# A change to a kernel

A Trainium2 kernel in raw Bass. Each change is traced through the code before it is run; then its result is given, and at the end why.

## The inputs

From the reference program:

~~~python
D_MODEL = 2048
BATCH = 1
SEQ = 128
DEPTH = 1
DEC_BATCH = 1
DEC_SEQ = 512
PAST_LEN = 128
GRID_W = 64
RET_HEADS = 8
RET_DK = 128
RET_DV = 128
D_RET = RET_HEADS * RET_DV
HG_HEADS = 8
HG_DK = 128
HG_DV = 128
D_HG = HG_HEADS * HG_DV
D_MIX = D_RET + D_HG
N_IN_PARTS = 9
D_IN = N_IN_PARTS * 1024
CHUNK = 64
ROPE_BASE = 10000.0
EPS = 1e-6
kernel_name = 'bidir_retention_hgrn2_hybrid_step'
F32 = jnp.float32
_drawn_inputs = setup_inputs
def setup_inputs(seed: int = 0) -> dict:
    key = jax.random.key(seed)
    ks = jax.random.split(key, 20)
    nrm = jax.random.normal
    state_ret_shape = (DEC_BATCH, DEPTH, RET_HEADS, RET_DK, RET_DV)
    state_hg_shape = (DEC_BATCH, DEPTH, HG_HEADS, HG_DK, HG_DV)
    base_decay = jnp.log(2.0 ** (-5.0 - jnp.arange(RET_HEADS, dtype=F32)))
    return {
        'x_prompt': nrm(ks[0], (BATCH, SEQ, D_MODEL), F32),
        'x_sample': nrm(ks[1], (DEC_BATCH, DEC_SEQ, D_MODEL), F32),
        'state_ret_fwd': nrm(ks[2], state_ret_shape, F32),
        'state_ret_bwd': nrm(ks[3], state_ret_shape, F32),
        'state_hgrn_fwd': nrm(ks[4], state_hg_shape, F32),
        'state_hgrn_bwd': nrm(ks[5], state_hg_shape, F32),
        'c': nrm(ks[6], (DEC_BATCH, D_MODEL), F32),
        'c_ctx': nrm(ks[7], (D_MODEL,), F32),
        'norm_w': 1.0 + 0.02 * nrm(ks[8], (DEPTH, D_MODEL), F32),
        'w_ada': 0.5 * D_MODEL ** -0.5 * nrm(ks[9], (DEPTH, D_MODEL, 3 * D_MODEL), F32),
        'b_ada': 0.02 * nrm(ks[10], (DEPTH, 3 * D_MODEL), F32),
        'w_in': D_MODEL ** -0.5 * nrm(ks[11], (DEPTH, D_MODEL, D_IN), F32),
        'ret_decay': base_decay[None, None, :] + 0.1 * nrm(ks[12], (DEPTH, 2, RET_HEADS), F32),
        'hg_lower_bounds': 0.1 * nrm(ks[13], (2, DEPTH + 1, D_HG), F32),
        'hg_norm_w': 1.0 + 0.02 * nrm(ks[14], (DEPTH, HG_DV), F32),
        'w_out': D_MIX ** -0.5 * nrm(ks[15], (DEPTH, D_MIX, D_MODEL), F32),
        'final_norm_w': 1.0 + 0.02 * nrm(ks[16], (D_MODEL,), F32),
    }
def setup_inputs(seed=0):
    import zlib
    import numpy as np
    out = dict(_drawn_inputs(seed))
    spreads = {}
    factors = {'state_hgrn_fwd': 5.947, 'state_hgrn_bwd': 6.983, 'hg_norm_w': 8.0, 'final_norm_w': 2.905}
    for name, (base, spread) in spreads.items():
        noise = np.random.default_rng([zlib.crc32(name.encode()), seed]).standard_normal(out[name].shape)
        drawn = base * np.exp(spread * noise) if base else spread * noise
        out[name] = __import__('jax').numpy.asarray(drawn.astype(out[name].dtype))
    for name, factor in factors.items():
        out[name] = (out[name] * factor).astype(out[name].dtype)
    return out
~~~

## The kernel

This version passes the check below. Parts that the changes do not touch are left out, as marked.

~~~python
from contextlib import ExitStack
import concourse.bass as bass
from concourse import mybir
P = 128
D_MODEL = 2048
KT = D_MODEL // P
CTX, LAT = 128, 512
T = CTX + LAT
TILES = T // P
HALF = T // 2
HEADS = 8
PARTS = 9
HEAD_COLS = HEADS * P
CHUNKS = 2 * PARTS
KC = KT // 2
CHUNK_COLS = KC * P
WIDE = 512
WK = CHUNK_COLS // WIDE
WCHUNKS = KT // WK
EARLY = 3
QUAD = P // 4
ADA_GROUPS = 2
ADA_COLS = D_MODEL // ADA_GROUPS
# ... lines 24 to 32 stand in the diff
LEVELS = 7
PRODUCTS = LEVELS + 1
DK_SCALE = float(P) ** -0.5
# ... lines 36 to 55 left out
def layer(nc, x_prompt, x_sample, s_ret_f, s_ret_b, s_hg_f, s_hg_b, c, c_ctx, norm_w, w_ada, b_ada,
# ... lines 57 to 59 left out
    with ctx:
        def sb(name, shape, dt=F32):
            return ctx.enter_context(nc.sbuf_tensor(name, shape, dt))
        class Signal:
            def __init__(self, name, each=1):
                self.sem, self.each = ctx.enter_context(nc.semaphore(name)), each
            def at(self, h, k=None):
                return self.each * h + (self.each if k is None else k)
        def due(signal, h, k=None):
            value = signal.at(h, k)
            return not isinstance(value, int) or value > 0
# ... lines 71 to 78 left out
        ps = ctx.enter_context(nc.psum_tensor("ps", [P, 8, 512], F32))
# ... lines 80 to 100 left out
        rq, rk, rvT = cols(T), cols(T), cols(T)
        rtok = cols(T).rearrange("p (t d) -> p t d", d=P)
        rsg = cols(T)
# ... lines 104 to 114 left out
        hq = cols(T)
# ... lines 116 to 118 left out
        KL = cols(2 * T).rearrange("p (s n) -> p s n", s=2)
# ... lines 120 to 188 left out
        wt_hi, wt_lo, wt_used = Signal("wt_hi", CHUNKS), Signal("wt_lo", CHUNKS), Signal("wt_used", CHUNKS)
        r_q, r_k, r_v, r_eg = Signal("r_q"), Signal("r_k"), Signal("r_v"), Signal("r_eg")
        r_silu = Signal("r_silu", 4)
# ... lines 192 to 200 left out
        h_q, h_ez, h_v = Signal("h_q"), Signal("h_ez", 2), Signal("h_v")
# ... lines 202 to 225 left out
        A, BB, C, DD = 4, 5, 6, 7
        w_ada_v = w_ada[0].rearrange("(p k) (s n) -> p k s n", k=KT, s=3)
        w_in_v = w_in[0].rearrange("(k p) n -> p k n", p=P)
        w_out_v = w_out[0].rearrange("(k p) n -> p k n", p=P)
        def tile_cols(t):
# ... lines 231 to 236 stand in the diff
            return ap.rearrange("p (t n) -> p t n", n=P)
        def blocks(ap, level):
            return ap.rearrange("p (b n) -> p b n", n=P >> level)
        def evac_order(nb):
            return [3, 4, 0, 1, 2] if nb == 1 else [0, 1, 2, 3, 4]
        def out_bank(nb, t):
            return ((0, 1, 2, 3, BB), (A, C, DD, 0, 1))[nb % 2][t]
        def ctx_scores(h, level):
            return ps[:, BB if h is not None or level == 0 else DD, 0:P]
        def ctx_sums(h):
            return ps[:, BB, 0:P] if h is not None else ps[:, DD, P:2 * P]
# ... lines 248 to 254 stand in the diff
        @block.sync
        def _(sp):
            def load_ada(c):
                group, k = c // KT, c % KT
                if c >= ADA_SLOTS:
                    sp.wait_ge(a_used.sem, a_used.at(c - ADA_SLOTS))
                sp.dma_start(ada_raw[:, c % ADA_SLOTS, :].rearrange("p (s n) -> p s n", s=2),
                             w_ada_v[:, k, 0:2, group * ADA_COLS:(group + 1) * ADA_COLS]).then_inc(a_landed[c % ADA_SLOTS].sem, 16)
            def load_gate(k):
# ... lines 264 to 266 left out
                else:
                    sp.wait_ge(a_used.sem, a_used.at(ADA_CHUNKS - GATE_SLOTS + slot))
                sp.dma_start(gate_raw[:, slot, :], w_ada_v[:, k, 2, :]).then_inc(g_landed[slot].sem, 16)
            sp.dma_start(c_raw[:, 0, :], c_ctx.rearrange("(p k) -> p k", k=KT)).then_inc(c_in.sem, 16)
            sp.dma_start(c_raw[:, 1, :], c[0].rearrange("(p k) -> p k", k=KT)).then_inc(c_in.sem, 16)
# ... lines 272 to 274 left out
            sp.dma_start(lgr, ret_decay.rearrange("l s h -> l (s h)").broadcast_to([P, 2 * HEADS])).then_inc(small_in.sem, 16)
            sp.dma_start(hnw, hg_norm_w.rearrange("l p -> p l")).then_inc(small_in.sem, 16)
            sp.dma_start(con[:, 0:NSTART], consts[:, 0:NSTART]).then_inc(con_start.sem, 16)
# ... lines 278 to 284 stand in the diff
                sp.dma_start(gate_row[g * QUAD:g * QUAD + 2, :],
                             b_ada[0:1, 2 * D_MODEL + g * WIDE:2 * D_MODEL + (g + 1) * WIDE].broadcast_to([2, WIDE])).then_inc(g_bias.sem, 16)
            def load(h, n):
                if n < 3:
                    if not (isinstance(h, int) and h == 0):
                        if due(wt_lo, h - 1, CHUNKS + n - 2):
                            sp.wait_ge(wt_lo.sem, wt_lo.at(h - 1, CHUNKS + n - 2))
# ... lines 292 to 298 stand in the diff
            def store_states(h, new_f, new_b, buf, ready, stored):
                sp.wait_ge(ready.sem, ready.at(h))
                for s, new in enumerate((new_f, new_b)):
                    sp.dma_start(new[0, 0, bass.ds(h, 1)].rearrange("h d v -> (h d) v"), buf[:, s, :]).then_inc(stored.sem, 16)
            def items(n, h, prev):
                if n == 2 and prev is None:
                    sp.dma_start(con[:, NSTART:NCONST], consts[:, NSTART:NCONST]).then_inc(con_in.sem, 16)
                if prev is None and n >= 1:
                    for k in gate_chunks(n - 1):
                        load_gate(k)
                if n == 14 and prev is None:
# ... lines 310 to 312 left out
                if n == 4 and prev is not None:
                    store_states(prev, n_ret_f, n_ret_b, rst, r_state, r_state_stored)
# ... lines 315 to 321 stand in the diff
                        sp.dma_start(rS0[:, s, :], old[0, 0, bass.ds(h, 1)].rearrange("h d v -> (h d) v")).then_inc(r_S0.sem, 16)
                if n == 8 and prev is not None:
                    store_states(prev, n_hg_f, n_hg_b, hst, h_state, h_state_stored)
                if n == 9 and h is not None:
                    sp.wait_ge(r_k.sem, r_k.at(h))
                    if prev is not None:
                        sp.wait_ge(r_stored.sem, r_stored.at(prev))
                    for src, dst in ((rq, rope_q), (rk, rope_k)):
                        for p in range(0, P, ROTARY):
                            q = p ^ ROTARY
                            sp.dma_start(dst[p:p + ROTARY, :], src[q:q + ROTARY, P:T]).then_inc(swapped.sem, 16)
                if n == 17 and prev is not None:
                    sp.wait_ge(h_out.sem, h_out.at(prev))
                    sp.dma_start(o_dram[bass.ds(prev + HEADS, 1)].rearrange("h d t -> (h d) t"), hr).then_inc(h_stored.sem, 16)
                if n == 17 and h is not None:
                    if due(pe_ho, h - 1):
                        sp.wait_ge(pe_ho.sem, pe_ho.at(h - 1))
                    if prev is None:
                        sp.wait_ge(g_used.sem, g_used.at(KT - 1))
                    for s, old, at in ((0, s_hg_f, 0), (1, s_hg_b, 3)):
# ... lines 342 to 349 stand in the diff
                head(h, h - 1)
            last = HEADS - 1
# ... lines 352 to 363 left out
            def load_w_out(m):
                nb, j = min(m // WCHUNKS, OUT_BLOCKS - 1), m % WCHUNKS
                if m < 2:
                    sp.wait_ge(wt_lo.sem, wt_lo.at(last))
# ... lines 368 to 413 left out
        def _(act):
            act.preload_act_table_set("natural_log_exp_and_others")
            act.wait_ge(c_in.sem, c_in.at(1))
            act.activation(c_sig, c_raw, ACT.Exp, scale=-1.0).then_inc(c_exp.sem, 1)
# ... lines 418 to 425 left out
            act.activation(lgt, lgr, ACT.Exp).then_inc(lg_act.sem, 1)
# ... lines 427 to 429 left out
            act.activation(rstd, rstd, ACT.Exp, scale=-0.5).then_inc(rstd_act.sem, 1)
# ... lines 431 to 433 left out
            act.activation(lbT, lbT, ACT.Exp).then_inc(lg_act.sem, 1)
            act.wait_ge(lg_steps.sem, lg_steps.at(0, 15))
            act.activation(kdec, kdec, ACT.Exp).then_inc(lg_act.sem, 1)
            for k in range(0, KT, 2):
                bank = 2 + 2 * (k % 3)
                act.wait_ge(x_tr.sem, x_tr.at(k))
                act.activation(x_in[:, 1:TILES, tile_cols(k)], tiles(ps[:, bank, :]), ACT.Copy)
                act.activation(x_in[:, 0, tile_cols(k)], ps[:, bank + 1, 0:P], ACT.Copy).then_inc(x_evac[0].sem, 1)
            def high_input(k):
                act.wait_ge(h_mod.sem, h_mod.at(k))
                act.activation(tiles(hT_hi[:, k, :]), x_in[:, :, tile_cols(k)], ACT.Copy).then_inc(h_hi.sem, 1)
            for k in range(ADA_K):
                high_input(k)
            def split(h, n):
                act.wait_ge(landed[n % 3].sem, landed[n % 3].at(h, 16 * (n // 3 + 1)))
                if n >= 2:
                    if due(wt_used, h, n - 1):
                        act.wait_ge(wt_used.sem, wt_used.at(h, n - 1))
                elif not (isinstance(h, int) and h == 0):
                    if due(wt_used, h - 1, CHUNKS + n - 1):
# ... lines 454 to 460 stand in the diff
                act.activation(halves(graw), proj(8), ACT.Copy).then_inc(h_graw.sem, 1)
            def items(n, h, prev):
                if prev is not None:
                    if n == 0:
                        act.wait_ge(pe_rss.sem, pe_rss.at(prev))
                        act.activation(rr[:, P:T], ps[:, C, :], ACT.Ln, scale=1.0 / P, bias=eps_col)
                        act.activation(rr[:, 0:P], ps[:, DD, 0:P], ACT.Ln, scale=1.0 / P, bias=eps_col).then_inc(r_rms.sem, 1)
                        act.wait_ge(r_rms.sem, r_rms.at(prev, 1))
                        act.activation(rr, rr, ACT.Exp, scale=-0.5).then_inc(r_rms.sem, 1)
# ... lines 470 to 472 left out
                        act.activation(hsg, graw, ACT.Exp, scale=-1.0).then_inc(h_eg.sem, 1)
                    if n == 1:
# ... lines 475 to 477 left out
                        act.activation(htok[:, 1:TILES, :], tiles(ps[:, A, :]), ACT.Copy)
                        act.activation(htok[:, 0, :], ps[:, BB, 0:P], ACT.Copy).then_inc(h_tok.sem, 1)
                    if n == 2:
                        act.wait_ge(pe_hkl.sem, pe_hkl.at(prev))
                        act.activation(kltok[:, 0:4, :], tiles(ps[:, C, :]), ACT.Copy)
                        act.activation(kltok[:, 4:8, :], tiles(ps[:, DD, :]), ACT.Copy).then_inc(h_kltok.sem, 1)
                    if n == 3:
# ... lines 485 to 487 left out
                        act.activation(hst[:, 0, :], ps[:, C, 0:P], ACT.Copy)
                        act.activation(hst[:, 1, :], ps[:, DD, 0:P], ACT.Copy).then_inc(h_state.sem, 1)
                    if 1 <= n <= LEVELS:
# ... lines 491 to 494 left out
                        act.activation(x, x, ACT.Exp).then_inc(xe.sem, 1)
                    if n == 11:
                        act.wait_ge(pe_ho.sem, pe_ho.at(prev))
                        act.activation(hsq[:, P:T], ps[:, C, :], ACT.Square)
                        act.activation(hsq[:, 0:P], ps[:, DD, 0:P], ACT.Square).then_inc(h_sq.sem, 1)
                    if n == 12:
                        act.wait_ge(pe_hss.sem, pe_hss.at(prev))
                        act.activation(hr[:, P:T], ps[:, A, :], ACT.Ln, scale=1.0 / P, bias=eps_col)
                        act.activation(hr[:, 0:P], ctx_sums(h), ACT.Ln, scale=1.0 / P, bias=eps_col).then_inc(h_rms.sem, 1)
                        act.wait_ge(h_rms.sem, h_rms.at(prev, 1))
# ... lines 505 to 531 stand in the diff
                    if due(pe_ho, h - 1):
                        act.wait_ge(pe_ho.sem, pe_ho.at(h - 1))
                    act.activation(halves(F[:, s, :]), proj(5 + s), ACT.Exp, scale=-1.0).then_inc(h_ez.sem, 1)
                if n == 16:
# ... lines 536 to 538 left out
                    act.activation(halves(hvT), proj(7), ACT.Copy).then_inc(h_v.sem, 1)
                if n == 13:
                    if prev is None:
                        act.wait_ge(con_in.sem, con_in.at(0))
                    act.wait_ge(strip_x.sem, strip_x.at(h, 3))
                    act.activation(strip, strip, ACT.Exp).then_inc(strip_e.sem, 1)
                    if due(h_silu, h - 1):
                        act.wait_ge(h_silu.sem, h_silu.at(h - 1))
                    for s in range(2):
                        col = bass.ds(s * HEADS + h, 1)
                        i = act.activation(rqd[:, s, :], rel[:, REL - LAT:REL], ACT.Exp, bias=dbias[:, col],
                                           scale=(lg if s == 0 else nlg)[:, col])
                    i.then_inc(r_dec.sem, 1)
                if n == 14:
                    act.wait_ge(pe_rtok.sem, pe_rtok.at(h))
                    act.activation(rtok[:, 1:TILES, :], tiles(ps[:, C, :]), ACT.Copy)
                    act.activation(rtok[:, 0, :], ps[:, DD, 0:P], ACT.Copy).then_inc(r_tok.sem, 1)
# ... lines 556 to 562 left out
                if n == 17:
                    act.wait_ge(pe_ro.sem, pe_ro.at(h))
                    act.activation(rsq[:, P:T], ps[:, A, :], ACT.Square)
                    act.activation(rsq[:, 0:P], ps[:, BB, 0:P], ACT.Square).then_inc(r_sq.sem, 1)
                    if due(r_state_stored, h - 1):
                        act.wait_ge(r_state_stored.sem, r_state_stored.at(h - 1))
                    act.activation(rst, ps[:, DD, 0:2 * P].rearrange("p (s n) -> p s n", s=2), ACT.Copy).then_inc(r_state.sem, 1)
                    act.wait_ge(h_scan.sem, h_scan.at(h))
                    act.activation(F, B, ACT.Exp).then_inc(h_eb.sem, 1)
                    act.wait_ge(h_klx.sem, h_klx.at(h))
                    act.activation(KL, KL, ACT.Exp).then_inc(h_ekl.sem, 1)
            def head(h, prev):
                for n in range(CHUNKS):
# ... lines 576 to 582 stand in the diff
                        if prev is not None:
                            items(CHUNKS - 1, prev, None)
                    else:
# ... lines 586 to 592 left out
            def split_o(kt):
# ... lines 594 to 599 left out
                if kt == 0:
                    act.wait_ge(wt_used.sem, wt_used.at(last))
                act.activation(hT_hi[:, kt, :], src, ACT.Copy).then_inc(o_hi.sem, 1)
            def split_w(m):
# ... lines 604 to 607 left out
                act.activation(w_hi[:, m % 2, :], raw[:, m % 2, :], ACT.Copy).then_inc(d_hi.sem, 1)
# ... lines 609 to 623 left out
            def last_norm(group, tokens):
# ... lines 625 to 627 left out
                act.activation(rstd_o[:, tokens], rstd_o[:, tokens], ACT.Exp, scale=-0.5).then_inc(fin_act.sem, 1)
            def finish_left(t):
# ... lines 630 to 632 left out
                act.activation(x, x, ACT.Copy, scale=rstd_o[:, t:t + 1]).then_inc(y_left[1].sem, 1)
# ... lines 634 to 649 left out
        def _(dve):
# ... lines 651 to 717 left out
            for k in range(1, KT, 2):
                bank = 2 + 2 * (k % 3)
                dve.wait_ge(x_tr.sem, x_tr.at(k))
                v.tensor_copy(x_in[:, 1:TILES, tile_cols(k)], tiles(ps[:, bank, :]))
                v.tensor_copy(x_in[:, 0, tile_cols(k)], ps[:, bank + 1, 0:P]).then_inc(x_evac[1].sem, 1)
# ... lines 723 to 726 left out
            def modulation(group):
                ks = slice(group * ADA_K, (group + 1) * ADA_K)
                dve.wait_ge(a_used.sem, a_used.at(group * KT + KT - 1))
                v.tensor_copy(mod_row, ps[:, ADA_BANKS[group], :]).then_inc(row_out.sem, 1)
                dve.wait_ge(row_tr.sem, row_tr.at(group))
                cols_of = ps[:, ADA_BANKS[group], :].rearrange("p (j s q m) -> p s q j m", j=4, s=2, q=2)
                for w in range(2):
                    i = v.tensor_tensor(mods[:, w, :, ks].rearrange("p s (q j) -> p s q j", q=2), cols_of[:, :, :, :, w],
                                        bias_cols[:, :, ks].rearrange("p s (q j) -> p s q j", q=2), ALU.add)
                mod_step(i)
                for w in range(2):
                    i = v.scalar_tensor_tensor(out=mods[:, w, 1, ks], in0=mods[:, w, 1, ks], scalar=1.0, in1=nw[:, ks],
                                               op0=ALU.add, op1=ALU.mult)
                mod_step(i)
# ... lines 741 to 760 left out
            def split(h, n):
                dve.wait_ge(wt_hi.sem, wt_hi.at(h, n + 1))
                v.tensor_tensor(w_lo[:, n % 2, :], raw[:, n % 3, :], w_hi[:, n % 2, :].bitcast(F32),
                                ALU.subtract).then_inc(wt_lo.sem, 1)
            def reciprocal_half(buf, half, signal):
                part = buf[:, half * HALF:(half + 1) * HALF]
                v.reciprocal(part, part).then_inc(signal.sem, 1)
            def items(n, h, prev):
                if prev is not None:
                    if n == 0:
                        dve.wait_ge(r_rms.sem, r_rms.at(prev, 2))
                        v.tensor_tensor(rr[:, P:T], ps[:, A, :], rr[:, P:T], ALU.mult)
                        v.tensor_tensor(rr[:, 0:P], ps[:, BB, 0:P], rr[:, 0:P], ALU.mult).then_inc(r_out.sem, 1)
                        dve.wait_ge(r_out.sem, r_out.at(prev, 1))
                        dve.wait_ge(r_silu.sem, r_silu.at(prev))
                        v.tensor_tensor(rr, rr, rsg, ALU.mult).then_inc(r_out.sem, 1)
# ... lines 777 to 792 left out
                    if 1 <= n <= LEVELS:
                        level = n - 1
                        half = P >> (level + 1)
# ... lines 796 to 802 left out
                        v.tensor_tensor(x[:, :, 0:half], bb[:, :, 0:half],
                                        bb[:, :, half:half + 1].broadcast_to([P, nblk, half]), ALU.subtract).then_inc(xq.sem, 1)
                        dve.wait_ge(xe.sem, xe.at(prev, level + 1))
                        v.tensor_tensor(buf, buf, hq, ALU.mult).then_inc(lq.sem, 1)
                    if n == 3:
# ... lines 808 to 811 left out
                        for i in range(3):
                            v.scalar_tensor_tensor(out=S[:, 0, i + 1, :], in0=S[:, 0, i, :], scalar=dec[:, 0, i + 1:i + 2],
                                                   in1=ps[:, C, tile_cols(i + 1)], op0=ALU.mult, op1=ALU.add)
                            v.scalar_tensor_tensor(out=S[:, 1, 2 - i, :], in0=S[:, 1, 3 - i, :], scalar=dec[:, 1, 4 - i:5 - i],
                                                   in1=ps[:, DD, tile_cols(3 - i)], op0=ALU.mult, op1=ALU.add).then_inc(h_S.sem, 1)
                            dve.wait_ge(h_S.sem, h_S.at(prev, i + 1))
                    if 3 <= n < 3 + PRODUCTS:
# ... lines 819 to 826 left out
                        if level == 0:
                            if due(pe_ho, prev - 1):
                                dve.wait_ge(pe_ho.sem, pe_ho.at(prev - 1))
                            v.tensor_copy(out, tiles(ps[:, A, :]))
                            v.tensor_copy(hsT[:, 0:P], ctx_scores(h, level)).then_inc(h_sT.sem, 1)
                        else:
                            dve.wait_ge(h_sT.sem, placed)
                            v.copy_predicated(out, mask(level).unsqueeze(1).broadcast_to([P, TILES - 1, P]), tiles(ps[:, A, :]))
                            v.copy_predicated(hsT[:, 0:P], mask(level), ctx_scores(h, level)).then_inc(h_sT.sem, 1)
                    if n == 12:
                        dve.wait_ge(h_rms.sem, h_rms.at(prev, 2))
                        v.scalar_tensor_tensor(out=hr[:, P:T], in0=ps[:, C, :], scalar=hnw, in1=hr[:, P:T], op0=ALU.mult, op1=ALU.mult)
                        v.scalar_tensor_tensor(out=hr[:, 0:P], in0=ps[:, DD, 0:P], scalar=hnw, in1=hr[:, 0:P],
                                               op0=ALU.mult, op1=ALU.mult).then_inc(h_out.sem, 1)
                        dve.wait_ge(h_out.sem, h_out.at(prev, 1))
# ... lines 842 to 860 stand in the diff
                        dve.wait_ge(con_in.sem, con_in.at(0))
                    if due(r_sT, h - 1):
# ... lines 863 to 869 left out
                if n == 13:
# ... lines 871 to 875 left out
                    v.tensor_tensor(rq[:, P:T], rq[:, P:T], rope_q, ALU.add)
                    v.tensor_tensor(rk[:, P:T], rk[:, P:T], rope_k, ALU.add).then_inc(roped.sem, 1)
# ... lines 878 to 897 left out
                if n == 15 or n == 16:
# ... lines 899 to 901 left out
                    for jt in range(2 * (n - 15), 2 * (n - 15) + 2):
                        dve.wait_ge(pe_rs.sem, pe_rs.at(h, jt + 1))
                        off = REL - LAT - jt * P
                        v.tensor_tensor(sT[:, jt * LAT:(jt + 1) * LAT], ps[:, A + jt % 2, :], strip[:, off:off + LAT],
                                        ALU.mult).then_inc(r_sT.sem, 1)
                    if n == 16:
                        dve.wait_ge(pe_rs.sem, pe_rs.at(h, 5))
                        v.tensor_tensor(sT[:, 4 * LAT:4 * LAT + P], ps[:, C, 0:P], strip[:, REL - LAT:REL - LAT + P],
# ... lines 910 to 913 left out
                if n == 17:
# ... lines 915 to 919 left out
                    bf, bb = tiles(B[:, 0, :]), tiles(B[:, 1, :])
                    v.tensor_tensor(tiles(KL[:, 0, :]), bf[:, :, P - 1:P].broadcast_to([P, TILES, P]), bf, ALU.subtract)
# ... lines 922 to 930 stand in the diff
                            items(CHUNKS - 1, prev, None)
                    else:
# ... lines 933 to 1029 left out
        def _(pool):
            g = nc.gpsimd
            def items(n, h, prev):
                if prev is not None:
# ... lines 1034 to 1036 left out
                    if 1 <= n <= LEVELS:
                        level = n - 1
                        half = P >> (level + 1)
# ... lines 1040 to 1059 left out
                if n == 13:
# ... lines 1061 to 1064 left out
                    g.tensor_tensor(rk[:, P:T], rk[:, P:T], cos, ALU.mult).then_inc(rope_cos.sem, 1)
# ... lines 1066 to 1093 left out
        def _(pe):
            mm = nc.tensor.matmul
            pe.wait_ge(cs_ready.sem, cs_ready.at(0))
            def ada_chunk(c):
                group, k, slot = c // KT, c % KT, c % ADA_SLOTS
                pe.wait_ge(a_landed[slot].sem, a_landed[slot].at(c // ADA_SLOTS))
                for g in range(4):
                    i = mm(ps[g * QUAD:(g + 1) * QUAD, ADA_BANKS[group], :], cs[:, k, :], ada_raw[:, slot, g * WIDE:(g + 1) * WIDE],
                           start=k == 0, stop=k == KT - 1)
                i.then_inc(a_used.sem, 1)
            def modulation_columns(group):
                pe.wait_ge(row_out.sem, row_out.at(group))
                for j in range(4):
                    i = nc.tensor.transpose(ps[:, ADA_BANKS[group], tile_cols(j)], mod_row[:, tile_cols(j)], ident)
                i.then_inc(row_tr.sem, 1)
            def input_columns(k):
                bank = 2 + 2 * (k % 3)
# ... lines 1111 to 1115 left out
                for t in range(1, TILES):
                    nc.tensor.transpose(ps[:, bank, tile_cols(t - 1)], x_in[:, t, tile_cols(k)], ident)
                nc.tensor.transpose(ps[:, bank + 1, 0:P], x_in[:, 0, tile_cols(k)], ident).then_inc(x_tr.sem, 1)
            for c_ in range(4):
                ada_chunk(c_)
# ... lines 1121 to 1123 left out
            for c_ in range(4, KT):
                ada_chunk(c_)
                if c_ >= 8:
                    for k in range(2 * (c_ - 8), 2 * (c_ - 8) + 2):
# ... lines 1128 to 1136 stand in the diff
                for g in range(4):
                    i = mm(ps[g * QUAD:(g + 1) * QUAD, DD, :], cs[:, k, :], gate_raw[:, slot, g * WIDE:(g + 1) * WIDE],
                           start=k == 0, stop=k == KT - 1)
# ... lines 1140 to 1163 stand in the diff
                        pe.wait_ge(h_v.sem, h_v.at(prev))
                        pe.wait_ge(r_out.sem, r_out.at(prev, 1))
                        for t in range(1, TILES):
                            nc.tensor.transpose(ps[:, A, tile_cols(t - 1)], hvT[:, tile_cols(t)], ident)
                        nc.tensor.transpose(ps[:, BB, 0:P], hvT[:, 0:P], ident).then_inc(pe_htok.sem, 1)
                    if n == 1:
                        pe.wait_ge(h_kl.sem, h_kl.at(prev))
                        for i, t in enumerate((0, 1, 2, 3)):
                            nc.tensor.transpose(ps[:, C, tile_cols(i)], KL[:, 0, tile_cols(t)], ident)
                        for i, t in enumerate((0, 2, 3, 4)):
                            ins = nc.tensor.transpose(ps[:, DD, tile_cols(i)], KL[:, 1, tile_cols(t)], ident)
                        ins.then_inc(pe_hkl.sem, 1)
                    if n == 2:
                        pe.wait_ge(h_kltok.sem, h_kltok.at(prev))
                        pe.wait_ge(h_tok.sem, h_tok.at(prev))
                        for i, t in enumerate((0, 1, 2, 3)):
                            mm(ps[:, C, tile_cols(i)], kltok[:, i, :], htok[:, t, :], start=True, stop=True)
                        for i, t in enumerate((0, 2, 3, 4)):
                            ins = mm(ps[:, DD, tile_cols(i)], kltok[:, 4 + i, :], htok[:, t, :], start=True, stop=True)
                        ins.then_inc(pe_hu.sem, 1)
                    if 2 <= n < 2 + PRODUCTS:
# ... lines 1185 to 1200 left out
                        mm(ctx_scores(h, level), XE[:, b, 1, 0:P], q[:, 0:P], start=True, stop=True).then_inc(pe_level.sem, 1)
                    if n == 10:
# ... lines 1203 to 1206 left out
                        for t in range(1, TILES):
                            out = ps[:, C, tile_cols(t - 1)]
                            mm(out, htok[:, t, :], hsT[:, tile_cols(t)], start=True, stop=False)
                            mm(out, S[:, 0, t - 1, :], F[:, 0, tile_cols(t)], start=False, stop=False)
                            mm(out, S[:, 1, t - 1, :], F[:, 1, tile_cols(t)], start=False, stop=True)
                        mm(ps[:, DD, 0:P], htok[:, 0, :], hsT[:, 0:P], start=True, stop=True).then_inc(pe_ho.sem, 1)
                    if n == 11:
                        pe.wait_ge(h_sq.sem, h_sq.at(prev))
                        mm(ps[:, A, :], ones, hsq[:, P:T], start=True, stop=True)
                        mm(ctx_sums(h), ones, hsq[:, 0:P], start=True, stop=True).then_inc(pe_hss.sem, 1)
                if h is None:
                    return
                if n == 13:
# ... lines 1220 to 1225 stand in the diff
                        nc.tensor.transpose(ps[:, C, tile_cols(t - 1)], rvT[:, tile_cols(t)], ident)
                    nc.tensor.transpose(ps[:, DD, 0:P], rvT[:, 0:P], ident)
                    nc.tensor.transpose(ps[:, DD, P:2 * P], rk[:, 0:P], ident).then_inc(pe_rtok.sem, 1)
# ... lines 1229 to 1231 left out
                if n == 14 or n == 15:
                    pe.wait_ge(roped.sem, roped.at(h))
                    for jt in range(2 * (n - 14), 2 * (n - 14) + 2):
# ... lines 1235 to 1237 left out
                        mm(ps[:, A + jt % 2, :], rk[:, tile_cols(1 + jt)], rq[:, P:T], start=True, stop=True).then_inc(pe_rs.sem, 1)
                    if n == 15:
                        pe.wait_ge(r_tok.sem, r_tok.at(h))
                        mm(ps[:, C, 0:P], rk[:, 0:P], rq[:, 0:P], start=True, stop=True).then_inc(pe_rs.sem, 1)
                if n == 16:
# ... lines 1243 to 1245 left out
                    for jt in range(4):
                        mm(ps[:, A, :], rtok[:, 1 + jt, :], sT[:, jt * LAT:(jt + 1) * LAT], start=jt == 0, stop=False)
                    for s in range(2):
                        mm(ps[:, A, :], rS0[:, s, :], rqd[:, s, :], start=False, stop=s == 1)
                    mm(ps[:, BB, 0:P], rtok[:, 0, :], sT[:, 4 * LAT:4 * LAT + P], start=True, stop=True)
                    for s in range(2):
                        ins = mm(ps[:, DD, tile_cols(s)], kts[:, s, :], rtok[:, 0, :], start=True, stop=True)
                    ins.then_inc(pe_ro.sem, 1)
                if n == 17:
                    if prev is None:
                        pe.wait_ge(con_in.sem, con_in.at(0))
                    pe.wait_ge(r_sq.sem, r_sq.at(h))
                    pe.wait_ge(r_state.sem, r_state.at(h))
                    mm(ps[:, C, :], ones, rsq[:, P:T], start=True, stop=True)
# ... lines 1260 to 1270 stand in the diff
                head(h, h - 1)
            last = HEADS - 1
            def out_tile(nb, j, kk, t):
                m, k = nb * WCHUNKS + j, j * WK + kk
                w = slice(kk * WIDE, (kk + 1) * WIDE)
                out = ps[:, out_bank(nb, t), :]
                mm(out, hT_hi[:, k, tile_cols(t)], w_hi[:, m % 2, w], start=k == 0, stop=False)
                mm(out, hT_hi[:, k, tile_cols(t)], w_lo[:, m % 2, w], start=False, stop=False)
                return mm(out, hT_lo[:, k, tile_cols(t)], w_hi[:, m % 2, w], start=False, stop=k == KT - 1)
            def first_block(j, kk, tokens=range(TILES)):
                pe.wait_ge(d_lo.sem, d_lo.at(0, j + 1))
                pe.wait_ge(o_lo.sem, o_lo.at(WK * j + kk))
                if j == 0 and kk == 0:
                    pe.wait_ge(h_graw.sem, h_graw.at(last))
                    pe.wait_ge(h_v.sem, h_v.at(last))
                for t in tokens:
                    i = out_tile(0, j, kk, t)
# ... lines 1288 to 1338 left out
            for half, tokens in enumerate((range(EARLY), range(EARLY, TILES))):
                for j in range(WCHUNKS):
                    pe.wait_ge(d_lo.sem, d_lo.at(OUT_BLOCKS - 1 + half, j + 1))
# ... lines 1342 to 1392 left out
~~~

## The check

Each version is built for the chip and then run in the instruction-level simulator with its race detector on. The run must end, and the outputs must be finite and agree with the reference within bounds. A version can fail by a data race, a semaphore race, a deadlock, NaN or inf, wrong values, a read of memory that it has not written, or a refusal by the build. The simulator fills memory that was never written with NaN and refuses most reads of bytes that still belong to an earlier tile.

## Change 1, to the kernel above

~~~diff
--- before.py
+++ after.py
@@ -24,9 +24,10 @@
 ADA_K = KT // ADA_GROUPS
 ADA_CHUNKS = ADA_GROUPS * KT
 ADA_SLOTS = 4
-ADA_BANKS = (0, 6)
+ADA_BANKS = (0, 7)
+AHEAD = 5
 GATE_SLOTS = 3
-GATE_STEPS = 12
+GATE_STEPS = range(AHEAD, 13)
 VECS = 4 * 8 + 3 * KT
 OUT_BLOCKS = D_MODEL // WIDE
 OUT_CHUNKS = (OUT_BLOCKS + 1) * WCHUNKS
@@ -231,6 +232,20 @@
             return slice(t * P, (t + 1) * P)
         def proj(i):
             return ps[:, 2 * (i % 2):2 * (i % 2) + 2, 0:HALF]
+        def first_head(h):
+            return isinstance(h, int) and h == 0
+        def ahead(h, i):
+            return first_head(h) and i < AHEAD - 1
+        def ahead_parts(i):
+            return ps[:, (2, 3, A, C)[i], :], ps[:, BB, tile_cols(i)]
+        def order(h, n):
+            if first_head(h) and n < 2 * AHEAD:
+                return n % AHEAD, n // AHEAD
+            return n // 2, n % 2
+        def used_by(h, i):
+            return 2 * AHEAD - 1 if ahead(h, i) else 2 * i + 2
+        def moved_at(h, i):
+            return 2 * AHEAD - 1 if ahead(h, i) else 2 * i + 2
         def halves(ap):
             return ap.rearrange("p (s n) -> p s n", s=2)
         def tiles(ap):
@@ -248,7 +263,8 @@
         def low_by(k):
             return k % 2
         def gate_chunks(n):
-            return range(n * KT // GATE_STEPS, (n + 1) * KT // GATE_STEPS) if n < GATE_STEPS else range(0)
+            each = KT // len(GATE_STEPS)
+            return range((n - AHEAD) * each, (n - AHEAD + 1) * each) if n in GATE_STEPS else range(0)
         def split_at(n):
             return (n - 2,) if 2 <= n < 2 + WCHUNKS else ()
         block = ctx.enter_context(nc.Block())
@@ -278,7 +294,7 @@
             sp.dma_start(vec_in[0:4 * HEADS, :], hg_lower.rearrange("s l (h d) -> (s l h) d", d=P)).then_inc(vec_landed.sem, 16)
             sp.dma_start(vec_in[4 * HEADS:4 * HEADS + 2 * KT, :], b_ada[0, 0:2 * D_MODEL].rearrange("(r d) -> r d", d=P)).then_inc(vec_landed.sem, 16)
             sp.dma_start(vec_in[4 * HEADS + 2 * KT:VECS, :], norm_w[0].rearrange("(r d) -> r d", d=P)).then_inc(vec_landed.sem, 16)
-            for c_ in range(ADA_CHUNKS):
+            for c_ in range(KT):
                 load_ada(c_)
             sp.wait_ge(g_clear.sem, g_clear.at(0))
             for g in range(4):
@@ -292,7 +308,7 @@
                 else:
                     if due(wt_lo, h, n - 2):
                         sp.wait_ge(wt_lo.sem, wt_lo.at(h, n - 2))
-                i, half = n // 2, n % 2
+                i, half = order(h, n)
                 sp.dma_start(raw[:, n % 3, :].rearrange("p (k n) -> p k n", k=KC),
                              w_in_v[:, half * KC:(half + 1) * KC, bass.ds(i * HEAD_COLS + h * P, P)]
                              ).then_inc(landed[n % 3].sem, 16)
@@ -315,7 +331,9 @@
                 if n == 6 and prev is not None:
                     sp.wait_ge(r_out.sem, r_out.at(prev))
                     sp.dma_start(o_dram[bass.ds(prev, 1)].rearrange("h d t -> (h d) t"), rr).then_inc(r_stored.sem, 16)
-                if n == 6 and h is not None:
+                if h is not None and n == (8 if first_head(h) else 6):
+                    if first_head(h):
+                        sp.wait_ge(wt_used.sem, wt_used.at(0, AHEAD + 1))
                     if due(pe_ro, h - 1):
                         sp.wait_ge(pe_ro.sem, pe_ro.at(h - 1))
                     for s, old in enumerate((s_ret_f, s_ret_b)):
@@ -342,8 +360,18 @@
                         sp.dma_start(S[:, s, at, :], old[0, 0, bass.ds(h, 1)].rearrange("h d v -> (h d) v")).then_inc(h_S0.sem, 16)
             def head(h, prev):
                 for n in range(CHUNKS):
-                    load(h, n)
+                    if not first_head(h) or n > AHEAD:
+                        load(h, n)
                     items(n, h, prev)
+            for n in range(3):
+                load(0, n)
+            for c_ in range(KT, ADA_CHUNKS):
+                load_ada(c_)
+                if c_ == KT + 7:
+                    load(0, 3)
+                if c_ == KT + 11:
+                    load(0, 4)
+            load(0, AHEAD)
             head(0, None)
             head(1, 0)
             with sp.Fori(2, HEADS) as h:
@@ -454,7 +482,13 @@
                         act.wait_ge(wt_used.sem, wt_used.at(h - 1, CHUNKS + n - 1))
                 act.activation(w_hi[:, n % 2, :], raw[:, n % 3, :], ACT.Copy).then_inc(wt_hi.sem, 1)
             def projected(h, i):
-                act.wait_ge(wt_used.sem, wt_used.at(h, 2 * i + 2))
+                act.wait_ge(wt_used.sem, wt_used.at(h, used_by(h, i)))
+            def part_out(h, i, dst, func, **how):
+                if ahead(h, i):
+                    lat, context = ahead_parts(i)
+                    act.activation(dst[:, P:T], lat, func, **how)
+                    return act.activation(dst[:, 0:P], context, func, **how)
+                return act.activation(halves(dst), proj(i), func, **how)
             def gate_columns(prev):
                 projected(prev, 8)
                 act.wait_ge(pe_ro.sem, pe_ro.at(prev))
@@ -505,27 +539,27 @@
                         act.activation(hr, hr, ACT.Exp, scale=-0.5).then_inc(h_rms.sem, 1)
                 if h is None:
                     return
-                if n == 2:
+                if n == moved_at(h, 0):
                     projected(h, 0)
                     if due(pe_ro, h - 1):
                         act.wait_ge(pe_ro.sem, pe_ro.at(h - 1))
-                    act.activation(halves(rq), proj(0), ACT.Copy).then_inc(r_q.sem, 1)
-                if n == 4:
+                    part_out(h, 0, rq, ACT.Copy).then_inc(r_q.sem, 1)
+                if n == moved_at(h, 1):
                     projected(h, 1)
-                    act.activation(halves(rk), proj(1), ACT.Copy, scale=DK_SCALE).then_inc(r_k.sem, 1)
-                if n == 6:
+                    part_out(h, 1, rk, ACT.Copy, scale=DK_SCALE).then_inc(r_k.sem, 1)
+                if n == moved_at(h, 2):
                     projected(h, 2)
-                    act.activation(halves(rvT), proj(2), ACT.Copy).then_inc(r_v.sem, 1)
-                if n == 8:
+                    part_out(h, 2, rvT, ACT.Copy).then_inc(r_v.sem, 1)
+                if n == moved_at(h, 3):
                     projected(h, 3)
                     if due(r_out, h - 1):
                         act.wait_ge(r_out.sem, r_out.at(h - 1))
-                    act.activation(halves(rsg), proj(3), ACT.Exp, scale=-1.0).then_inc(r_eg.sem, 1)
-                if n == 10:
+                    part_out(h, 3, rsg, ACT.Exp, scale=-1.0).then_inc(r_eg.sem, 1)
+                if n == moved_at(h, 4):
                     projected(h, 4)
                     if due(pe_level, h - 1):
                         act.wait_ge(pe_level.sem, pe_level.at(h - 1))
-                    act.activation(halves(hq), proj(4), ACT.Copy).then_inc(h_q.sem, 1)
+                    part_out(h, 4, hq, ACT.Copy).then_inc(h_q.sem, 1)
                 if n == 12 or n == 14:
                     s = (n - 12) // 2
                     projected(h, 5 + s)
@@ -576,7 +610,7 @@
                     if prev is not None and n == 1:
                         gate_columns(prev)
                     split(h, n)
-                    if prev is None and n == 1:
+                    if prev is None and n == AHEAD:
                         for k in range(ADA_K, KT):
                             high_input(k)
                     if n == 0:
@@ -842,19 +876,24 @@
                         v.tensor_tensor(hr, hr, hsg, ALU.mult).then_inc(h_out.sem, 1)
                 if h is None:
                     return
-                if n == GATE_STEPS and prev is None:
+                if n == GATE_STEPS[-1] and prev is None:
                     dve.wait_ge(g_used.sem, g_used.at(KT - 1))
                     dve.wait_ge(g_bias.sem, g_bias.at(0))
                     v.tensor_tensor(gate_row, ps[:, DD, :], gate_row, ALU.add).then_inc(gate_ready.sem, 1)
-                if n == 8:
+                if n == moved_at(h, 3):
                     dve.wait_ge(r_eg.sem, r_eg.at(h))
                     v.tensor_scalar(rsg, rsg, 1.0, None, ALU.add).then_inc(r_silu.sem, 1)
                     dve.wait_ge(r_silu.sem, r_silu.at(h, 1))
                     reciprocal_half(rsg, 0, r_silu)
-                if n == 9:
+                if n == moved_at(h, 3) + 1:
                     reciprocal_half(rsg, 1, r_silu)
                     dve.wait_ge(r_silu.sem, r_silu.at(h, 3))
-                    v.tensor_tensor(halves(rsg), halves(rsg), proj(3), ALU.mult).then_inc(r_silu.sem, 1)
+                    if ahead(h, 3):
+                        lat, context = ahead_parts(3)
+                        v.tensor_tensor(rsg[:, P:T], rsg[:, P:T], lat, ALU.mult)
+                        v.tensor_tensor(rsg[:, 0:P], rsg[:, 0:P], context, ALU.mult).then_inc(r_silu.sem, 1)
+                    else:
+                        v.tensor_tensor(halves(rsg), halves(rsg), proj(3), ALU.mult).then_inc(r_silu.sem, 1)
                 if n == 12:
                     tmp = sT[:, 0:REL]
                     if prev is None:
@@ -922,9 +961,10 @@
                     v.tensor_tensor(tiles(KL[:, 1, :]), bb[:, :, 0:1].broadcast_to([P, TILES, P]), bb, ALU.subtract).then_inc(h_klx.sem, 1)
             def head(h, prev):
                 for n in range(CHUNKS):
+                    if prev is None and n == AHEAD:
+                        modulation(1)
                     split(h, n)
-                    if prev is None and n == 1:
-                        modulation(1)
+                    if prev is None and n == AHEAD:
                         inputs(1)
                     if n == 0:
                         if prev is not None:
@@ -1128,9 +1168,6 @@
                         input_columns(k)
             modulation_columns(0)
             pe.wait_ge(x_evac[0].sem, x_evac[0].at(KT // 2 - 1))
-            for c_ in range(KT, 2 * KT):
-                ada_chunk(c_)
-            modulation_columns(1)
             def gate_chunk(k):
                 slot = k % GATE_SLOTS
                 pe.wait_ge(g_landed[slot].sem, g_landed[slot].at(k // GATE_SLOTS))
@@ -1140,24 +1177,33 @@
                 i.then_inc(g_used.sem, 1)
             freed = {0: (h_graw, 1, None), 1: (h_v, 1, None), 2: (r_q, 0, None), 3: (r_k, 0, None), 4: (r_v, 0, None),
                      5: (r_silu, 0, 4), 6: (h_q, 0, None), 7: (h_ez, 0, 1), 8: (h_ez, 0, 2)}
-            def chunk(h, n):
-                i, half = n // 2, n % 2
-                pe.wait_ge(wt_lo.sem, wt_lo.at(h, n + 1))
-                if half == 0:
-                    signal, back, k = freed[i]
-                    if due(signal, h - back, k):
-                        pe.wait_ge(signal.sem, signal.at(h - back, k))
-                out = [ps[:, 2 * (i % 2) + s, 0:HALF] for s in range(2)]
-                for kk in range(KC):
+            def chunk(h, n, pieces=1, piece=0):
+                i, half = order(h, n)
+                if piece == 0:
+                    pe.wait_ge(wt_lo.sem, wt_lo.at(h, n + 1))
+                    if half == 0 and not ahead(h, i):
+                        if first_head(h) and i == 5:
+                            pe.wait_ge(r_k.sem, r_k.at(0))
+                        signal, back, k = freed[i]
+                        if due(signal, h - back, k):
+                            pe.wait_ge(signal.sem, signal.at(h - back, k))
+                if ahead(h, i):
+                    lat, context = ahead_parts(i)
+                    out = ((lat, slice(P, T)), (context, slice(0, P)))
+                else:
+                    out = [(ps[:, 2 * (i % 2) + s, 0:HALF], slice(s * HALF, (s + 1) * HALF)) for s in range(2)]
+                for kk in range(piece * KC // pieces, (piece + 1) * KC // pieces):
                     k = half * KC + kk
                     w = slice(kk * P, (kk + 1) * P)
-                    if isinstance(h, int) and h == 0 and n < 2:
+                    if first_head(h) and n in (0, AHEAD):
                         pe.wait_ge(h_lo[low_by(k)].sem, h_lo[low_by(k)].at(k // 2))
                     for step, (wt, x) in enumerate(((w_hi, hT_hi), (w_hi, hT_lo), (w_lo, hT_hi))):
-                        for s in range(2):
-                            ins = mm(out[s], wt[:, n % 2, w], x[:, k, s * HALF:(s + 1) * HALF],
-                                     start=k == 0 and step == 0, stop=k == KT - 1 and step == 2)
-                ins.then_inc(wt_used.sem, 1)
+                        for bank, cols_of in out:
+                            first = k == 0 and step == 0 and not (ahead(h, i) and i > 0 and cols_of.start == 0)
+                            ins = mm(bank, wt[:, n % 2, w], x[:, k, cols_of],
+                                     start=first, stop=k == KT - 1 and step == 2)
+                if piece == pieces - 1:
+                    ins.then_inc(wt_used.sem, 1)
             def stage(n, h, prev):
                 if prev is not None:
                     if n == 0:
@@ -1220,6 +1266,7 @@
                     pe.wait_ge(r_v.sem, r_v.at(h))
                     if prev is None:
                         pe.wait_ge(gate_ready.sem, gate_ready.at(0))
+                        pe.wait_ge(r_silu.sem, r_silu.at(0))
                     if due(h_out, h - 1, 1):
                         pe.wait_ge(h_out.sem, h_out.at(h - 1, 1))
                     for t in range(1, TILES):
@@ -1260,11 +1307,18 @@
                     mm(ps[:, DD, 0:P], ones, rsq[:, 0:P], start=True, stop=True).then_inc(pe_rss.sem, 1)
             def head(h, prev):
                 for n in range(CHUNKS):
-                    chunk(h, n)
+                    if not first_head(h) or n >= AHEAD - 1:
+                        chunk(h, n)
                     if prev is None:
                         for k in gate_chunks(n):
                             gate_chunk(k)
                     stage(n, h, prev)
+            for c_ in range(KT, ADA_CHUNKS):
+                ada_chunk(c_)
+                at = c_ - KT
+                if at % 4 > 0:
+                    chunk(0, at // 4, 3, at % 4 - 1)
+            modulation_columns(1)
             head(0, None)
             head(1, 0)
             with pe.Fori(2, HEADS) as h:
~~~

### Trace

1. Hunks in order.
- Constants: `ADA_BANKS = (0, 7)`, `AHEAD = 5`, `GATE_STEPS = range(5, 13)`.
- Helpers `first_head`, `ahead`, `ahead_parts`, `order`, `used_by`, `moved_at`. Head 0's parts 0 to 3 get latent banks 2, 3, 4, 6 and a 128-column slice of bank 5 each.
- `gate_chunks`: 16 gate rows over steps 5 to 12.
- SP: ada loads 16 to 31 move after `load(0, 0..2)`, with `load(0, 3)`, `load(0, 4)` and `load(0, 5)` among or after them; `load` uses `order`; the `rS0` load moves to step 8 in head 0.
- ACT: `projected` waits on `used_by`; `part_out` writes rq, rk, rvT, rsg, hq; the late `high_input` calls move to step 5.
- DVE: gate row at step 12, rsg steps at `moved_at(h, 3)`, `modulation(1)` and `inputs(1)` at step 5.
- PE: ada group 1 is interleaved with pieces of chunks 0 to 3; `chunk` gains pieces, new outputs and a start rule; stage 13 waits on `r_silu`; `head` starts chunks at 4 for head 0.

2. Order of parts in head 0. `order(0, n)` is (n % 5, n // 5) for n < 10. So n = 0..4 are first halves of parts 0..4, n = 5..9 second halves of the same parts, and n = 10 gives (5, 0). Weight columns and k ranges use the same pair on SP and PE, so raw contents match. `used_by(0, 0..3)` is 9, which counts chunks 0 to 8, the last being part 3's second half. `used_by(0, 4)` is 10, after chunk 9. These counts are consistent with the order.

3. PSUM bits in bank 5. Do four context groups in one bank clear each other? `first = k == 0 and step == 0 and not (ahead(h, i) and i > 0 and cols_of.start == 0)`. Part 0 starts with the flag and clears the bank's bits; parts 1 to 3 use disjoint columns and no flag. The Trainium skill's PSUM page says such matmuls overwrite where the bit is clear and then accumulate. As far as the bits go, the idiom holds, since chunk 0 precedes chunks 1 to 3 and second halves have k ≥ 8.

4. Banks 2 to 6 against the input transposes. `input_columns(15)` writes banks 2 and 3, evacuated by DVE, and chunk 0 writes bank 2. Is the evacuation finished? Chunk 0 waits `wt_lo.at(0, 1)`, incremented by a DVE subtract issued after the odd evacuation loop, and the PSUM page describes the VectorE queue as strict FIFO. The even side has `pe.wait_ge(x_evac[0].sem, x_evac[0].at(KT // 2 - 1))`. Bank 7 for ada group 1 was last written by k = 14, an even column covered by that wait. Closed.

5. SP and PE around the ada interleave. `load(0, 3)` follows `load_ada(23)`, which needs `a_used` for chunk 19, so value 20. PE reaches ada chunk 19 directly after `ada_chunk(16..18)` and two pieces of chunk 0 (at = 1 and 2). Chunk 0 needs `wt_lo` ≥ 1 and `h_lo` for k = 0..7, all available from raw slot 0 and `modulation(0)`. The third piece comes at at = 3, after `ada_chunk(19)`. `load(0, 3)` then needs `wt_lo` ≥ 2, which DVE's split of chunk 1 gives without `wt_used`. Chunk 3's pieces come at at = 13, 14, 15, and raw slot 0 for n = 3 is loaded by then. `wt_hi` for n = 3 needs `wt_used` ≥ 2, from chunks 0 and 1. No cycle here. After the loop `wt_used` is 4.

6. `modulation_columns(1)` waits `row_out` at 2. DVE reaches `modulation(1)` at n = 5 after `split(0, 4)`, which needs `wt_hi` ≥ 5; ACT's split of n = 4 waits `wt_used` ≥ 3. Then DVE waits `a_used` ≥ 32, which PE has already issued. No cycle.

7. `head(0, None)` on PE begins work at n = 4 with `chunk(0, 4)`. `order(0, 4)` is (4, 0), so `half == 0`. `ahead(0, 4)` asks whether 4 < 4, which is false. So the branch `if half == 0 and not ahead(h, i):` is entered. The extra r_k wait is for i == 5 only. Then `signal, back, k = freed[i]` with `4: (r_v, 0, None)`. `due(r_v, 0, None)` computes `r_v.at(0)` = 1·0 + 1 = 1, above zero, so PE executes a wait for r_v ≥ 1. Who increments r_v?

8. The printed increment is `part_out(h, 2, rvT, ACT.Copy).then_inc(r_v.sem, 1)` under `if n == moved_at(h, 2)`. For h = 0, `moved_at(0, 2)` = 2·5 − 1 = 9. Directly before it stands `projected(h, 2)`, a wait for `wt_used` ≥ `wt_used.at(0, 9)` = 9. Only a finished `chunk` increments `wt_used`; chunks 0 to 3 have brought it to 4. The fifth increment belongs to chunk 4 itself, which stands behind the r_v wait.

9. Could ACT get to that increment otherwise? It must first pass `split(0, 6)`, which waits `wt_used.at(0, 5)` = 5. With `wt_used` at 4, ACT stops there even before step 9. Could PE run chunk 5 onward while waiting? The waits sit in PE's own stream, and chunks 5 to 8 are issued after chunk 4. No path raises `wt_used` past 4. Before the change the same entry was satisfiable: part 2 had its two halves as chunks 4 and 5, and part 4 began at chunk 8, by which point `wt_used` could be 6. The new order puts part 4's first half before any part's second half, and the guard excuses only parts 0 to 3.

10. Could another increment of r_v exist in left-out lines? `r_v = Signal("r_v")` counts one per head, and stage 13 waits `r_v.at(h)` before transposing rvT. A second increment per head would break that count, so the ACT copy is the producer. The cycle is PE chunk 4 → r_v → ACT step 9 → `wt_used` 9 → PE chunk 4.

11. Remaining places, briefly. For i = 5 the wait on r_k covers banks 2 and 3, since r_k follows r_q on ACT. Gate rows write bank 7 from step 5 after `chunk(0, 5)`, whose `h_lo` waits for k = 8..15 follow `modulation(1)`'s reads. The gate total is 8 steps of 2, hence 16. Stage 13's `r_silu.at(0)` = 4 guards bank 6 against DVE's read in `ahead_parts(3)`. None of these fails earlier.

12. Weighing. The early matmuls, bank sharing and loads before chunk 4 close on printed waits. The r_v wait of chunk 4 cannot be met under any schedule, because its producer needs five further chunks from the engine that waits. The forecast is a hang in head 0, with PE waiting on r_v, ACT on `wt_used`, and SP and DVE stalled behind them.

Verdict before the run: it deadlocks (chance of passing: 3 in 100).

### Result

The version deadlocked.

~~~text
DeadlockException: Deadlock detected!
simulate(): machine quiescent with 55 timeline(s) still parked — deadlock:
  core 0 I-151: parked on SemWait { wait: SyncWait { sync_type: semaphore, id: 130, ant_name: Some("g_used"), wait_mode: sem_ge_imm, wait_value: Some(1), wait_reg: None }, receive_overhead_ns: 0 }
  core 0 I-1743: parked on SemWait { wait: SyncWait { sync_type: semaphore, id: 145, ant_name: Some("wt_hi"), wait_mode: sem_ge_imm, wait_value: Some(7), wait_reg: None }, receive_overhead_ns: 7 }
  core 0 I-2827: parked on SemWait { wait: SyncWait { sync_type: semaphore, id: 167, ant_name: Some("swapped"), wait_mode: sem_ge_imm, wait_value: Some(128), wait_reg: None }, receive_overhead_ns: 35 }
[cut]
~~~

## Why change 1 failed

Another version passed the same check. Against the failing version:

~~~diff
--- before.py
+++ after.py
@@ -340,7 +340,7 @@
                         sp.dma_start(rS0[:, s, :], old[0, 0, bass.ds(h, 1)].rearrange("h d v -> (h d) v")).then_inc(r_S0.sem, 16)
                 if n == 8 and prev is not None:
                     store_states(prev, n_hg_f, n_hg_b, hst, h_state, h_state_stored)
-                if n == 9 and h is not None:
+                if h is not None and n == (11 if first_head(h) else 9):
                     sp.wait_ge(r_k.sem, r_k.at(h))
                     if prev is not None:
                         sp.wait_ge(r_stored.sem, r_stored.at(prev))
@@ -1181,7 +1181,7 @@
                 i, half = order(h, n)
                 if piece == 0:
                     pe.wait_ge(wt_lo.sem, wt_lo.at(h, n + 1))
-                    if half == 0 and not ahead(h, i):
+                    if half == 0 and not (first_head(h) and i < AHEAD):
                         if first_head(h) and i == 5:
                             pe.wait_ge(r_k.sem, r_k.at(0))
                         signal, back, k = freed[i]
@@ -1201,7 +1201,8 @@
                         for bank, cols_of in out:
                             first = k == 0 and step == 0 and not (ahead(h, i) and i > 0 and cols_of.start == 0)
                             ins = mm(bank, wt[:, n % 2, w], x[:, k, cols_of],
-                                     start=first, stop=k == KT - 1 and step == 2)
+                                     start=first, stop=k == KT - 1 and step == 2,
+                                     skip_group_check=ahead(h, i) and cols_of.start == 0)
                 if piece == pieces - 1:
                     ins.then_inc(wt_used.sem, 1)
             def stage(n, h, prev):
~~~

PE's first chunk in `head(0, None)` is chunk 4, which `order` makes part 4, half 0. Since `ahead(0, 4)` is `i < AHEAD - 1`, that is 4 < 4, it is false. The guard `if half == 0 and not ahead(h, i):` therefore applies `freed[4] = (r_v, 0, None)`, a wait for r_v ≥ 1. ACT gives r_v at `moved_at(0, 2)` = 9, after `projected` has seen `wt_used` ≥ 9. Chunks 0 to 3 leave `wt_used` at 4, and the fifth increment is chunk 4's own.

The message fits. ACT's split 5 needs `wt_used` ≥ 4 and passes; split 6 needs 5 and stops. So `wt_hi` stays at 6 and the wait for 7 parks. `gate_chunk(0)` lies behind chunk 4, so `g_used` ≥ 1 is never met. The `swapped` wait is likely downstream. PE's own wait is not among the printed lines.

The repaired guard, `not (first_head(h) and i < AHEAD)`, removes the wait for part 4. This cures the cycle: in head 0, banks 0 and 1 hold no earlier projection for part 4 to wait for. The rule comes from the code: an engine may not wait for a signal whose producer needs that engine's later work. A chip would hang too, because the cycle is in the program's semaphores; the Trainium skill lists unsatisfiable waits as a cause of hangs.

The trace in hindsight. The forecast was right, and by the real cause: steps 7 to 9 decided it, and the printed `wt_hi` and `g_used` waits agree with their count of `wt_used` = 4.

Step 5 is false where it says "`load(0, 3)` then needs `wt_lo` ≥ 2, which DVE's split of chunk 1 gives". The code waits `wt_lo.at(h, n - 2)`, which is 1 for n = 3, and the split of chunk 0 gives it. The conclusion of no cycle there survives.

The result settles that chunks 0 to 3 finished, since `wt_hi` reached 6. The later accesses in step 11 were not reached in this run. Step 10 argued about left-out lines from the one-per-head count.

To carry over. When a chunk order is changed, recompute for each chunk the bank-release wait against the new position of its producer, and test the guard that exempts early chunks at its boundary index, here part `AHEAD - 1`.
